# A change to a kernel

A Trainium2 kernel in raw Bass. Each change is traced through the code before it is run; then its result is given, and at the end why.

## The inputs

From the reference program:

~~~python
D_MODEL = 1024
BATCH = 1
SEQ = 512
DEPTH = 2
DEC_BATCH = 8
DEC_SEQ = 8
PAST_LEN = 2048
PAGE_SIZE = 128
HEAD_DIM = 64
N_MIXERS = 4
H_A = D_MODEL // (N_MIXERS * HEAD_DIM)
H_B = D_MODEL // (N_MIXERS * HEAD_DIM)
H_C = D_MODEL // (N_MIXERS * HEAD_DIM)
H_D = D_MODEL // (N_MIXERS * HEAD_DIM)
MIX_WIDTH = (H_A + H_B + H_C + H_D) * HEAD_DIM
DK_B = HEAD_DIM // 2
GLA_RANK = 16
GLA_TAU = 16.0
CHUNK = 64
Q_BLOCK = 128
ROPE_THETA = 500000.0
ROPE_DIMS = HEAD_DIM // 4
DILATIONS = ((128, 1), (512, 4), (2048, 16))
MAX_WINDOW = 2048
SB_BIAS_INIT = -6.0
D_FF = 2 * D_MODEL
EPS = 1e-6
PROJ_SIZES = (
    H_A * HEAD_DIM, H_A * HEAD_DIM, H_A * HEAD_DIM, H_A, H_A, H_A * HEAD_DIM,
    H_B * DK_B, H_B * DK_B, H_B * HEAD_DIM, H_B * HEAD_DIM, GLA_RANK,
    H_C * HEAD_DIM, H_C * HEAD_DIM, H_C * HEAD_DIM,
    H_D * HEAD_DIM, H_D * HEAD_DIM, H_D * HEAD_DIM,
)
N_IN = sum(PROJ_SIZES)
kernel_name = "hybrid_mlstm_gla_dilated_stickbreak_decoder_step"
~~~

The reference program's inputs, by name, type and shape:

~~~text
x_prompt: float32 [1, 512, 1024]
x_sample: float32 [8, 8, 1024]
cache_sb_k: float32 [2, 160, 128, 4, 64]
cache_sb_v: float32 [2, 160, 128, 4, 64]
page_table: int32 [8, 16]
cache_win_k: float32 [2, 8, 2048, 4, 64]
cache_win_v: float32 [2, 8, 2048, 4, 64]
state_mlstm_c: float32 [2, 8, 4, 64, 64]
state_mlstm_n: float32 [2, 8, 4, 64]
state_mlstm_m: float32 [2, 8, 4]
state_gla_s: float32 [2, 8, 4, 32, 64]
g_ffn1_pre: float32 [2, 1024]
w_ffn1_in: float32 [2, 1024, 4096]
w_ffn1_out: float32 [2, 2048, 1024]
g_ffn1_post: float32 [2, 1024]
g_mix_pre: float32 [2, 1024]
w_in: float32 [2, 1024, 3352]
b_ig: float32 [2, 4]
b_fg: float32 [2, 4]
g_head_a: float32 [2, 256]
w_gla_a2: float32 [2, 16, 128]
b_gla_a: float32 [2, 128]
g_head_b: float32 [2, 256]
b_sb: float32 [2, 4]
w_out: float32 [2, 1024, 1024]
g_mix_post: float32 [2, 1024]
g_ffn2_pre: float32 [2, 1024]
w_ffn2_in: float32 [2, 1024, 4096]
w_ffn2_out: float32 [2, 2048, 1024]
g_ffn2_post: float32 [2, 1024]
~~~

## The kernel

This version passes the check below. Parts that the changes do not touch are left out, as marked.

~~~python
from contextlib import ExitStack, contextmanager
import math
import numpy as np
import concourse.bass as bass
from concourse import mybir
ALU = mybir.AluOpType
ACT = mybir.ActivationFunctionType
AX = mybir.AxisListType
F32 = mybir.dt.float32
I32 = mybir.dt.int32
F32R = mybir.dt.float32r
D_MODEL = 1024
SEQ = 512
DEPTH = 2
DEC_BATCH = 8
DEC_SEQ = 8
# ... lines 17 to 20 left out
HD = 64
H = 4
DK_B = HD // 2
RANK = 16
TAU = 16.0
CHUNK = 64
D_FF = 2 * D_MODEL
EPS = 1e-6
ROPE_HALF = HD // 8
# ... lines 30 to 32 left out
P = 128
KC = D_MODEL // P
W4 = H * HD
NS = DEC_BATCH * DEC_SEQ
NT = SEQ + NS
PT_TILES = SEQ // P
TILES = PT_TILES + 1
ROWS = [P] * PT_TILES + [NS]
HALF = NT // 2
# ... lines 42 to 46 left out
NEAR = DILATIONS[1][0]
FAR_TILES = (PAST_LEN - NEAR) // (2 * P)
WIN_TILES = FAR_TILES + NEAR // P
UT = 4
SG = 4
# ... lines 52 to 54 left out
PARTS = ((slice(0, P), slice(0, PT_TILES)), (slice(0, NS), slice(PT_TILES, TILES)))
# ... lines 56 to 74 left out
    rs, rh, rq = p // (H * DEC_SEQ), p // DEC_SEQ % H, p % DEC_SEQ
# ... lines 76 to 116 left out
        S = dict(**{s: st.enter_context(nc.semaphore(f"{name}_{s}")) for s in sems.split()})
        st2 = ExitStack()
        def sb(n, shape, dt=F32):
            return st.enter_context(nc.sbuf_tensor(f"{name}_{n}", shape, dt))
# ... lines 121 to 132 left out
def stepper(eng, sem):
    n = [0]
    def step(ins):
        n[0] += 1
        ins.then_inc(sem, 1)
        eng.wait_ge(sem, n[0])
    return step
def layer_row(w, l):
    return w[bass.ds(l, 1), :].rearrange("o n -> (o n)").partition_broadcast(P)
# ... lines 142 to 145 left out
SLOT = 2048
Y_SUM, X_SUM = 6, 7
LAST_BANK = X_SUM
# ... lines 149 to 171 left out
    (_, src, width), = BLOCKS[0][1]
# ... lines 173 to 179 left out
    return dict(sq=sb("y_sq", [P, 2, HALF]), t=sb("t", [P, HALF]), tmp=sb("tmp", [P, 2, HALF]),
                xsq=sb("x_sq", [P, 4, HALF]))
# ... lines 182 to 202 left out
    f, half, _ = units[q]
# ... lines 204 to 218 left out
        dve.tensor_tensor(acc, acc, F["sq"][:, q % 2], ALU.add).then_inc(S["y_added"], 1)
# ... lines 220 to 222 left out
    f, half, _ = last_unit(kind)
    bank = E["ps"][:, LAST_BANK, 0:HALF]
# ... lines 225 to 229 left out
    dve.tensor_tensor(acc, acc, F["sq"][:, 0], ALU.add).then_inc(S["y_added"], 1)
# ... lines 231 to 251 left out
def fin_vector(dve, E, S, F, N, tiles, low=True, behind=None):
# ... lines 253 to 256 left out
        dve.tensor_tensor(F["tmp"][:, n % 2], E["Y"][:, f, hs], E["inv"][:, hs], ALU.mult).then_inc(S["tmp_done"], 1)
# ... lines 258 to 260 left out
        dve.tensor_tensor(E["X"][:, f, hs], E["X"][:, f, hs], F["tmp"][:, n % 2], ALU.add).then_inc(S["x_new"], 1)
# ... lines 262 to 347 left out
    _, visits = out_plan(nk)
# ... lines 349 to 371 left out
        cols = slice(f * P % width, f * P % width + P)
# ... lines 373 to 448 left out
AQ, BQ, BK, CQ, DQ, AK, CK, DK = 0, 2, 3, 4, 6, 8, 8, 12
# ... lines 450 to 456 left out
GATE_ROWS = LOWRANK + RANK
QK_SCALE = HD ** -0.5
# ... lines 459 to 469 left out
        gate = sb("gate", [P, 4, HALF])
# ... lines 471 to 606 left out
                dve.tensor_tensor(gate[:, j, :], E["ps"][:, pair_of(i, j), 0:HALF], inv_x[:, half_of(j // 2)],
                                  ALU.mult).then_inc(S["scaled"], 1)
            def gated(i, j):
                dve.wait_ge(S["silu_done"], 4 * i + j + 1)
                dve.tensor_tensor(gate[:, j, :], gate[:, j, :], E["ps"][:, pair_of(i, j) + 1, 0:HALF],
                                  ALU.mult).then_inc(S["a_done"], 1)
# ... lines 613 to 646 left out
def project(nc, E, M, l, w_in, kind, side, early):
# ... lines 648 to 650 left out
    GATE_COL = W4
    BANKS = 6
    with stage(nc, "pr", sems) as (S, sb, block):
# ... lines 654 to 660 left out
        for b, (kind_, parts) in enumerate(BLOCKS):
# ... lines 662 to 860 left out
        def _(dve):
            def evict(u):
# ... lines 863 to 866 left out
                for rs, out, src, scale in copies(u):
                    if kind_ == "rows":
                        ins = dve.tensor_scalar(out, src, column(m), None, ALU.mult)
                    else:
                        ins = dve.scalar_tensor_tensor(out, src, scale, inv_x[rs, half_of(half)], ALU.mult, ALU.mult)
# ... lines 872 to 897 left out
def place(nc, name, at, shape, dt=F32):
    return nc.alloc_sbuf_tensor_at(name, shape, dt, offset=at)
def carve(region, at, shape):
    n = 1
    for x in shape[1:]:
        n *= x
    v = region[0:shape[0], at:at + n]
    if len(shape) == 2:
        return v
    names = "abcdef"[:len(shape) - 1]
    sizes = dict(zip(names, shape[1:]))
    return v.rearrange(f"p ({' '.join(names)}) -> p {' '.join(names)}", **sizes)
SBUF_END = 229344
ROOM = SBUF_END - 4 * (2 * KC * NT + 3 * 2 * SLOT)
ROOM_W = ROOM + 4 * 2 * KC * NT
# ... lines 913 to 918 stand in the diff
def part(S, prefix):
    return {n[len(prefix) + 1:]: x for n, x in S.items() if n.startswith(prefix + "_")}
def paced(last, weights):
    total, plan, seen = sum(weights), [], 0
    for w in weights:
# ... lines 924 to 955 stand in the diff
                dve.tensor_tensor(v, tmp[rs, a, ts], tmp[rs, b, ts], op).then_inc(S["rotated"], 1)
        yield
        for t, r in enumerate(ROWS):
            dve.wait_ge(S["turned_k"], t + 1)
            src = E["ps"][:, K_BANK, 0:2 * r].rearrange("p (k t) -> p k t", k=2)
            dve.tensor_copy(M["CKT"][0:HD, 0:H:2, tok(t)], src[0:HD])
            dve.tensor_copy(M["CKT"][HD:P, 1:H:2, tok(t)], src[HD:P]).then_inc(S["k_out"], 1)
            yield
# ... lines 964 to 975 stand in the diff
        pe.wait_ge(M["mx"]["ml_n_copied"], 2)
        for t, r in enumerate(ROWS):
            for at, bank, out, turned in ((0, Q_BANK, "q_out", "turned_q"), (W4, K_BANK, "k_out", "turned_k")):
                if t >= 1:
                    pe.wait_ge(S[out], t)
                for pair in range(2):
                    mm = pe.transpose(E["ps"][:, bank, pair * r:(pair + 1) * r],
                                      M["CQK"][:r, t, at + pair * P:at + (pair + 1) * P], E["ident"][:r, :r])
# ... lines 984 to 1018 stand in the diff
        for pair in range(2):
            n = 2 * t + pair
            act.wait_ge(S["head_turned"], n + 1)
            act.activation(M["mixT"][:, chunk + pair, tok(t)], E["ps"][:, bank + n % 2, 0:r], ACT.Copy).then_inc(S["head_out"], 1)
    yield
def head_tensor(pe, E, S, h, bank):
# ... lines 1025 to 1027 left out
    for t, r in enumerate(ROWS):
        for pair in range(2):
            n = 2 * t + pair
            if n >= 2:
                pe.wait_ge(S["head_out"], n - 1)
            pe.transpose(E["ps"][:, bank + n % 2, 0:r], h[:r, t, pair * P:(pair + 1) * P],
# ... lines 1034 to 1043 stand in the diff
                       "n_turned n_copied")
def mlstm(nc, E, M, l, I, O, C, side):
    S = part(M["mx"], "ml")
    left = place(nc, "ml_left", LEFT, [P, LEFT_WORDS])
    room = left[:, 0:4 * NT]
    lines = place(nc, "ml_lines", ROOM, [P, 3072])
    small = iter(range(4 * NT, LEFT_WORDS))
    def sb(n, shape):
        at = [next(small) for _ in range(math.prod(shape[1:]))][0]
        return carve(left, at, shape)
    later = side["zw"][:].rearrange("p g n -> p (g n)")
    ig, fy, sp_, lf, lfc, floor, bsum, wrow, ws = (
        carve(room, k * NT, [H, NT]) if k < 4 else carve(lines, (k - 4) * NT, [H, NT]) for k in range(9))
    em, keep = carve(E["A"], 0, [H, NT]), M["keep"]
# ... lines 1058 to 1065 stand in the diff
    pair_last = place(nc, "ml_pair_last", SPARE + 4 * (512), [NS, DEC_BATCH // 2, P])
    m = place(nc, "ml_m", SPARE + 4 * (1024), [H, NT])
    arow = place(nc, "ml_arow", SPARE + 4 * (1024 + NT), [P, NT])
# ... lines 1069 to 1071 left out
    gain = carve(E["A"], 2 * NT + 512, [P, W4])
# ... lines 1073 to 1078 left out
    cols = sb("cols", [P, 3, TILES, H])
    ea_col = sb("ea_col", [NS, H])
    decay = sb("decay", [P, 4, H])
    den = sb("den", [P, TILES, H])
    den2 = sb("den2", [P, TILES, H])
    pn = sb("pn", [4 * H, P])
    np_ = sb("np", [H, HD])
    ps = E["ps"]
    AUX, QB, BC, SC, OUT, PS, SS, NB = 3, 2, 0, 1, (2, 3), 2, (0, 1), 0
# ... lines 1088 to 1090 left out
    U = len(units)
# ... lines 1092 to 1097 left out
    def sync_program(sp):
# ... lines 1099 to 1105 left out
        for q in range(4):
            sp.dma_start(n0[H * q:H * q + H, :].rearrange("p (j d) -> p j d", j=2), nv[q]).then_inc(S["state"], 16)
        cv = I["state_mlstm_c"][bass.ds(l, 1)].rearrange("o (q j) h d e -> j h (o d) q e", j=2)
# ... lines 1109 to 1115 stand in the diff
        sp.dma_start(O["p_mlstm_c"][bass.ds(l, 1)].rearrange("o b h d e -> d (o b h) e"), pc[:, :, 0:HD]).then_inc(M["ml_stored"], 16)
        n += 1
# ... lines 1118 to 1137 left out
        n += 5
        yield
# ... lines 1140 to 1146 stand in the diff
        yield
        dve.wait_ge(S["cleared"], 1)
        dve.wait_ge(S["bias"], 48)
# ... lines 1150 to 1176 left out
        for rs, ts in PARTS:
# ... lines 1178 to 1195 left out
        for rs, ts in PARTS:
            kv = M["KA"][rs, ts, :].rearrange("p t (h d) -> p t h d", h=H)
            step(dve.tensor_tensor(kv, kv, cols[rs, 1, ts, :].unsqueeze(3).to_broadcast(list(kv.shape)), ALU.mult))
        for h in range(H):
            dve.tensor_tensor(km[:, h], M["KA"][:NS, PT_TILES, h * HD:(h + 1) * HD].unsqueeze(1).to_broadcast(
# ... lines 1201 to 1206 stand in the diff
            r, w = ROWS[c], width(c)
            if u >= 2:
# ... lines 1209 to 1216 stand in the diff
        for h in range(H):
            dve.wait_ge(S["out_copied"], H)
            dve.tensor_tensor(c0[:, :, h, :], c0[:, :, h, :],
                              decay[:, :, h].unsqueeze(2).to_broadcast([P, 4, HD + 1]), ALU.mult).then_inc(S["s_state_added"], 1)
            dve.wait_ge(S["s_state_added"], 2 * h + 1)
            dve.wait_ge(S["s_state_done"], h + 1)
# ... lines 1223 to 1246 stand in the diff
        act.activation(sp_[:], fy[:], ACT.Abs).then_inc(S["act_to_dve"], 1)
        act.wait_ge(S["act_to_dve"], 1)
        act.activation(sp_[:], sp_[:], ACT.Exp, scale=-1.0).then_inc(S["act_to_dve"], 1)
# ... lines 1250 to 1262 left out
        for u, (h, c) in enumerate(units):
# ... lines 1264 to 1267 left out
            act.activation(ex[:r, u % 2, 0:w], ps[:r, BC, 0:w], ACT.Exp,
                           bias=cols[:r, 0, c, h:h + 1]).then_inc(S["weights_done"], 1)
# ... lines 1270 to 1276 left out
            yield
        yield
# ... lines 1279 to 1292 stand in the diff
        yield
        yield
        pe.wait_ge(S["exps_done"], 3)
# ... lines 1296 to 1325 left out
        def outputs(u):
            h, c = units[u]
            r, bank = ROWS[c], OUT[h % 2]
# ... lines 1329 to 1371 left out
        yield
        pe.wait_ge(S["p_state_copied"], 1)
# ... lines 1374 to 1384 stand in the diff
def gla(nc, E, M, l, I, O, C, side):
    NCH = SEQ // CHUNK
    S = part(M["mx"], "gl")
    spent = M["RB"][:]
    s_state = carve(spent, 0, [P, DEC_BATCH, W4])
# ... lines 1390 to 1396 stand in the diff
    e1 = left(0, [P, NT])
    keep, low = mid, rest[0:RANK]
    qh, att = carve(room, 0, [P, 2, H * P]), carve(room, 1024, [P, 2, H * P])
    qh, att = (x.rearrange("p s (h t) -> p s h t", h=H) for x in (qh, att))
    kdt, s_qi = carve(room, 2048, [P, TILES, P]), left(0, [P, DEC_BATCH, NS])
    state = place(nc, "gl_state", SPARE, [P, NCH + 1, W4])
# ... lines 1403 to 1406 left out
    head_cols = left(1344, [P, W4])
    req_tok = carve(spent, (DEC_BATCH + TILES) * W4, [P, DEC_BATCH, NS])
# ... lines 1409 to 1415 stand in the diff
    ps = E["ps"]
    PRE, ATT, KEYS, UPD, OUT = (2, 3), 0, 1, 2, 3
    S_UPD = (1, 2)
# ... lines 1419 to 1421 left out
    def sync_program(sp):
        sp.wait_ge(M["mx"]["ml_head_scaled"], len(PARTS))
# ... lines 1424 to 1440 stand in the diff
        sp.wait_ge(S["state_new"], NCH)
        for h in range(H):
# ... lines 1443 to 1449 left out
        for h in range(H):
            sp.dma_start(O["s_gla_s"][bass.ds(l, 1), :, h].rearrange("o r d e -> d (o r) e"),
                         s_state[h * DK_B:(h + 1) * DK_B, :, h * HD:(h + 1) * HD]).then_inc(M["gl_stored"], 16)
# ... lines 1453 to 1466 stand in the diff
                              ALU.add).then_inc(S["y_ready"], 1)
        dve.wait_ge(S["y_ready"], 2)
        yield
# ... lines 1470 to 1476 stand in the diff
                                (chunks(bsum)[1], chunks(mid)[1], chunks(rest)[1], DEC_SEQ)):
            shape = [P, v.shape[1], size]
            step(dve.tensor_tensor(mv, v, v[:, :, size // 2 - 1:size // 2].to_broadcast(shape), ALU.subtract))
            step(dve.tensor_tensor(rv, v[:, :, size - 1:size].to_broadcast(shape), v, ALU.subtract))
        step(dve.tensor_copy(whole[:, 0:NCH], bsum[:, CHUNK - 1:SEQ:CHUNK]))
# ... lines 1482 to 1487 stand in the diff
            dve.tensor_tensor(dst[:], M["TR"][:, x, :], e[:], ALU.mult).then_inc(S["factors_ready"], 1)
        dve.wait_ge(S["factors_ready"], 4)
        dve.wait_ge(S["exps_done"], 5)
        yield
        def spread_query(t):
# ... lines 1493 to 1495 left out
            dve.tensor_tensor(qh[:, t % 2, :, 0:r], qq[:, tok(t)].unsqueeze(1).to_broadcast([P, H, r]),
                              head[:].unsqueeze(2).to_broadcast([P, H, r]), ALU.mult).then_inc(S["query_ready"], 1)
        spread_query(0)
        spread_query(1)
# ... lines 1500 to 1505 stand in the diff
            dve.wait_ge(S["att_done"], t + 1)
            if t >= 2:
# ... lines 1508 to 1513 left out
            if t < PT_TILES:
                dve.wait_ge(S["update_done"], 2 * t + 2)
                for j in range(2):
                    c = 2 * t + j
                    step(dve.tensor_tensor(upd[:], ps[:, UPD, j * W4:(j + 1) * W4], head_cols[:], ALU.mult))
                    dve.scalar_tensor_tensor(state[:, c + 1, :], state[:, c, :], whole[:, c:c + 1], upd[:],
                                             ALU.mult, ALU.add).then_inc(S["state_new"], 1)
                    dve.wait_ge(S["state_new"], c + 1)
            else:
# ... lines 1523 to 1545 stand in the diff
        act.activation(sp_[:], y[:], ACT.Abs).then_inc(S["act_to_dve"], 1)
        act.wait_ge(S["act_to_dve"], 1)
        act.activation(sp_[:], sp_[:], ACT.Exp, scale=-1.0).then_inc(S["act_to_dve"], 1)
        act.wait_ge(S["act_to_dve"], 2)
        act.activation(sp_[:], sp_[:], ACT.Ln, bias=1.0).then_inc(S["act_to_dve"], 1)
# ... lines 1551 to 1580 stand in the diff
        yield
        pe.wait_ge(S["factors_ready"], 4)
        pe.wait_ge(M["mx"]["ro_q_out"], TILES)
# ... lines 1584 to 1631 left out
        for s in range(DEC_BATCH):
            if s >= 2:
                pe.wait_ge(S["s_state_new"], s - 1)
            pe.matmul(ps[:, S_UPD[s % 2], 0:W4], s_kd[:, s, :], M["BVG"][:NS, PT_TILES, 0:W4], start=True,
# ... lines 1636 to 1644 stand in the diff
PROMPT_UNITS = [(i, h, kind) for i in range(PT_TILES) for h in range(H) for kind in ("window", "stick")]
# ... lines 1646 to 1662 left out
    return dict(turn_at=turn_at, out_at=out_at, final_at=final_at, events=events, outs=outs, ticks=ticks,
                turned_units=sorted(range(len(PROMPT_UNITS)), key=lambda u: events["unit", u]),
                finals=sorted((k for k in events if k[0] == "final"), key=lambda k: events[k]))
PA_SEMS = ("consts scores_done z_ready negated row_ready abs_done exp_done ln_done f_done sum_done scanned a_ready "
           "masked turned turn_free out_done inverse rows_ready final_copied ones_ready stored out_weights")
def prompt_attention(nc, E, M, l, I, O, C, side):
    G = prompt_plan()
# ... lines 1670 to 1676 left out
    S = part(M["mx"], "pa")
    ps = E["ps"]
    region = place(nc, "pa_left", LEFT, [P, LEFT_WORDS])
    def left(at, shape):
        return carve(region, at, shape)
    win_mask = place(nc, "pa_win_mask", ROOM, [P, SEQ])
# ... lines 1683 to 1685 left out
    mx = left(513, [P, PT_TILES, H])
# ... lines 1687 to 1689 left out
    bias = left(896, [P, H])
# ... lines 1691 to 1713 left out
        for _ in PROMPT_STEPS:
# ... lines 1715 to 1823 left out
    def scalar_program(act):
        for t in range(G["ticks"]):
# ... lines 1826 to 1837 left out
            for i, kind in G["final_at"].get(t, ()):
                e, chunk = events["final", i, kind], 4 if kind == "window" else 6
# ... lines 1840 to 1861 left out
    return dict(sync=sync_program, tensor=tensor_program, scalar=scalar_program, vector=vector_program,
                load_ahead=load_ahead, release_pages=release_pages)
SLOTS = 4
# ... lines 1865 to 1871 stand in the diff
    passes, units, chunks = [], [], []
# ... lines 1873 to 1891 left out
        passes.append(dict(kind=kind, window=window, g=g, unit0=unit0, end=end, chunk0=first, chunks=len(groups),
                           row=nth["window"] if window else None))
# ... lines 1894 to 1942 left out
    return dict(passes=passes, units=units, chunks=chunks, turn_at=turn_at, value_at=value_at, ends=ends, ticks=ticks,
                events=events, scored=scored, valued=valued)
def sample_attention(nc, st, E, M, l, I, C):
    ps = E["ps"]
    DQT, DKT = M["TR"][:, DQ:DQ + 2, :], M["TR"][:, DK:DK + H, :]
    G = side_plan()
    passes, units, chunks = G["passes"], G["units"], G["chunks"]
    U, NP_ = len(units), len(G["passes"])
# ... lines 1951 to 1963 left out
    S = {s: st.enter_context(nc.semaphore(f"sa_{s}")) for s in sems.split()}
    def sb(n, shape, dt=F32):
        return st.enter_context(nc.sbuf_tensor(f"sa_{n}", shape, dt))
# ... lines 1967 to 1971 left out
    pT = place(nc, "sa_pT", ROOM + 4 * (2 * SLOTS * SG * W4), [P, 2, UT * P])
    kt = place(nc, "sa_kt", ROOM_W, [P, 2, 2, SG * P])
# ... lines 1974 to 1980 stand in the diff
    rows = place(nc, "sa_rows", ROOM_W + 38400, [P, W4])
    tiny = sb("tiny", [P, 8])
    one, b, bcol, mx, total = (carve(tiny, at, shape) for at, shape in (
# ... lines 1984 to 1996 left out
    def load_unit(sp, values, n):
        m, i, t = units[n]
        c = chunks[m]
        slot, sem = (vn[:, n % SLOTS], vsem[n % SLOTS]) if values else (keys_at(n), pagesem[n % SLOTS])
# ... lines 2001 to 2037 left out
    def sync_tick(sp, t):
        nc.disable_value_cache = True
        if t == 0:
            for n in range(SLOTS):
                load_unit(sp, True, n)
# ... lines 2043 to 2048 stand in the diff
                sp.wait_ge(S["out_units"], G["valued"]["unit", n])
# ... lines 2050 to 2317 left out
    spent = [("scores_done", max(G["scored"].values())), ("scanned", len(sticks))]
    for name, events, parity in (("turned_a", ev_a, 0), ("turned_b", ev_b, 1)):
        spent.append((name, max(events["p", c["m"]] for c in sticks if c["m"] % 2 == parity) + 1))
    return dict(S=S, zw=zw, spent=spent, ticks=G["ticks"], early_sync=early_sync, early_gpsimd=early_gpsimd,
# ... lines 2322 to 2329 stand in the diff
    seen, weights = dict.fromkeys(STEPS, 0), []
    for tag in ORDER:
# ... lines 2332 to 2334 left out
    plan = paced(side["ticks"], weights)
# ... lines 2336 to 2346 left out
    with nc.Block() as block:
        @block.sync
        def _(sp):
            weave(sp, "sync")
            parts["pa"]["load_ahead"](sp)
# ... lines 2352 to 2357 stand in the diff
        def _(pe):
            weave(pe, "tensor")
# ... lines 2360 to 2406 left out
def mixing(nc, E, l, I, O, C):
    with ExitStack() as ctx:
        def sb(n, shape, dt=F32):
            return ctx.enter_context(nc.sbuf_tensor(n, shape, dt))
        TR = ctx.enter_context(nc.sbuf_tensor("TR", [P, TR_TILES, NT], F32, side="right"))
        RB = ctx.enter_context(nc.sbuf_tensor("RB", [P, TILES * (5 * W4 + H * (HD + 1))], F32, side="right"))
        KV = TILES * H * (HD + 1)
        M = dict(
            TR=TR, gates=sb("gates", [GATE_ROWS, NT]), RB=RB,
            KA=carve(RB, 0, [P, TILES, W4]), AO=carve(RB, TILES * W4, [P, TILES, W4]),
            VA=carve(RB, 2 * TILES * W4, [P, TILES, H, HD + 1]),
            CV=carve(RB, 2 * TILES * W4 + KV, [P, TILES, W4]),
            DKV=carve(RB, 3 * TILES * W4 + KV, [P, TILES, 2 * W4]),
# ... lines 2420 to 2426 left out
            M["mx"] = {n: sem(n) for n in ("ml_bias", "ml_keep", "ro_consts")}
# ... lines 2428 to 2445 left out
                M["mx"].update({f"{tag}_{n}": sem(f"{tag}_{n}") for n in names.split() if f"{tag}_{n}" not in M["mx"]})
            mixers(nc, E, M, l, I, O, C, side)
            clear(nc, {**side["S"], **E["page_sems"], **M["mx"], "ml_stored": M["ml_stored"], "gl_stored": M["gl_stored"]})
# ... lines 2449 to 2542 left out
                    dve.tensor_copy(out, src).then_inc(S["dve_out"], 1)
# ... lines 2544 to 2604 left out
                    dve.tensor_copy(dst, src).then_inc(S["dve_out"], 1)
# ... lines 2606 to 2623 left out
def program(nc, I, O, C):
    with ExitStack() as ctx:
        def sb(n, shape, dt=F32):
            return ctx.enter_context(nc.sbuf_tensor(n, shape, dt))
        E = dict(
            x=sb("x", [P, TILES * D_MODEL]), room=ctx.enter_context(nc.sbuf_tensor("room", [P, 2 * KC * NT + 3 * 2 * SLOT], F32, side="right")),
            A=sb("A", [P, 4 * NT]), ident=sb("ident", [P, P]), mean=sb("mean", [P, P]), eps=sb("eps", [P, 1]),
# ... lines 2631 to 2633 left out
            ps=ctx.enter_context(nc.psum_tensor("ps", [P, 8, 512], F32)))
# ... lines 2635 to 2674 left out
    arrays, I, O, C = {}, {}, {}, {}
# ... lines 2676 to 2678 left out
        I[name] = nc.dram_tensor(f"in_{name}", a.shape, mybir.dt.from_np(a.dtype), kind="ExternalInput").ap()
# ... lines 2680 to 2682 left out
    for name, shape in OUTPUTS.items():
# ... lines 2684 to 2687 left out
~~~

## The check

Each version is built for the chip and then run in the instruction-level simulator with its race detector on. The run must end, and the outputs must be finite and agree with the reference within bounds. A version can fail by a data race, a semaphore race, a deadlock, NaN or inf, wrong values, a read of memory that it has not written, or a refusal by the build. The simulator fills memory that was never written with NaN and refuses most reads of bytes that still belong to an earlier tile. The race detector takes semaphore waits and drains, with what follows from them, as order. Queue order serves between TensorE's matmuls and transposes, except in the row-tile case below; on another engine it does not order a compute instruction's write after an earlier compute instruction's read, whatever the distance. It also counts as data races, when nothing orders them, two engines on one PSUM bank and 32-partition quadrant, reads included; two matmuls from different row tiles of one tiling mode into one bank and quadrant; and two Pool instructions in which different Q7 cores both read or both write the same 16 partitions, the cores being counted from each operand's start partition. A wait on an engine's compute instruction covers its earlier compute instructions. Most reads of SBUF or PSUM bytes last written under another tensor's name are refused, padding included.

## Change 1, to the kernel above

~~~diff
--- before.py
+++ after.py
@@ -913,6 +913,7 @@
 TR_AT = ROOM - 4 * TR_TILES * NT
 RB_AT = (TR_AT - 4 * TILES * (5 * W4 + H * (HD + 1))) // 32 * 32
 SPARE = ROOM_W + 4 * 9856
+MASK_AT = ROOM_W + 27136
 LEFT_WORDS = 2976
 LEFT = (RB_AT - 4 * LEFT_WORDS) // 32 * 32
 EARLY_SLOTS = 3
@@ -924,32 +925,30 @@
         seen += w
         plan.append(round(last * seen / total))
     return plan
-RO_SEMS = "consts dve_step turned_q turned_k q_out k_out dve_out rotated"
-RO_STEPS = [1] * (2 + TILES)
+RO_SEMS = "consts turned_q turned_k q_out k_out dve_out rotated"
+RO_STEPS = [0] * 3 + [1] * TILES
 def rotary(nc, E, M, l, O, C, side):
     S = part(M["mx"], "ro")
     cos, sin = M["cos"], M["sin"]
-    tmp = place(nc, "ro_tmp", ROOM + 4 * 1792, [P, 4, TILES, 2 * H, ROPE_HALF])
+    tmp = place(nc, "ro_tmp", MASK_AT, [P, 4, TILES, 2 * H, ROPE_HALF])
     Q_BANK, K_BANK = 0, 1
     def sync_program(sp):
         for _ in RO_STEPS:
             yield
     def vector_program(dve):
-        step = stepper(dve, S["dve_step"])
         dve.wait_ge(S["consts"], 32)
-        for rs, ts in PARTS:
-            for t in range(ts.start, ts.stop):
-                v = M["CQK"][rs, t, :].rearrange("p (h d) -> p h d", h=2 * H)
-                shape = [rs.stop, 2 * H, ROPE_HALF]
-                x1, x2 = v[:, :, 0:ROPE_HALF], v[:, :, ROPE_HALF:2 * ROPE_HALF]
-                for k, (x, f) in enumerate(((x1, cos), (x2, sin), (x1, sin), (x2, cos))):
-                    ins = dve.tensor_tensor(tmp[rs, k, t], x, f[rs, t, :].unsqueeze(1).to_broadcast(shape), ALU.mult)
-                    if k == 3:
-                        step(ins)
-                    else:
-                        ins.then_inc(S["dve_out"], 1)
-        yield
-        dve.wait_ge(S["dve_out"], 3 * TILES)
+        for t, r in enumerate(ROWS):
+            rs = slice(0, r)
+            if t == 2:
+                yield
+            v = M["CQK"][rs, t, :].rearrange("p (h d) -> p h d", h=2 * H)
+            shape = [r, 2 * H, ROPE_HALF]
+            x1, x2 = v[:, :, 0:ROPE_HALF], v[:, :, ROPE_HALF:2 * ROPE_HALF]
+            for k, (x, f) in enumerate(((x1, cos), (x2, sin), (x1, sin), (x2, cos))):
+                dve.tensor_tensor(tmp[rs, k, t], x, f[rs, t, :].unsqueeze(1).to_broadcast(shape),
+                                  ALU.mult).then_inc(S["dve_out"], 1)
+        yield
+        dve.wait_ge(S["dve_out"], 4 * TILES)
         for rs, ts in PARTS:
             for a, b, o, op in ((0, 1, 0, ALU.subtract), (2, 3, ROPE_HALF, ALU.add)):
                 v = M["CQK"][rs, ts, :].rearrange("p t (h d) -> p t h d", h=2 * H)[:, :, :, o:o + ROPE_HALF]
@@ -964,12 +963,14 @@
     def scalar_program(act):
         yield
         yield
+        yield
         for t, r in enumerate(ROWS):
             act.wait_ge(S["turned_q"], t + 1)
             act.activation(M["CQT"][:, :, tok(t)], E["ps"][:, Q_BANK, 0:2 * r].rearrange("p (k t) -> p k t", k=2),
                            ACT.Copy, scale=QK_SCALE).then_inc(S["q_out"], 1)
             yield
     def tensor_program(pe):
+        yield
         yield
         yield
         pe.wait_ge(S["rotated"], 4)
@@ -984,35 +985,21 @@
                 mm.then_inc(S[turned], 1)
             yield
     return dict(sync=sync_program, tensor=tensor_program, scalar=scalar_program, vector=vector_program)
-HEAD_SEMS = "squared ssq_done root_log root_done head_gated head_scaled head_turned head_out "
-def head_vector(dve, S, B, h, gate):
-    n = len(PARTS)
-    for rs, ts in PARTS:
-        dve.tensor_tensor(B["sq"][rs, ts], h[rs, ts], h[rs, ts], ALU.mult).then_inc(S["squared"], 1)
-    dve.wait_ge(S["squared"], n)
-    for rs, ts in PARTS:
-        dve.tensor_reduce(B["ssq"][rs, ts, :], B["sq"][rs, ts].rearrange("p t (h d) -> p t h d", h=H), AX.X,
-                          ALU.add).then_inc(S["ssq_done"], 1)
-    for rs, ts in PARTS:
-        dve.tensor_tensor(h[rs, ts], h[rs, ts], gate[rs, ts], ALU.mult).then_inc(S["head_gated"], 1)
+HEAD_SEMS = "squared ssq_done gate_gained head_gated root_log root_done head_scaled head_turned head_out "
+def head_vector(dve, S, views):
     yield
-    dve.wait_ge(S["head_gated"], n)
-    dve.wait_ge(S["root_done"], n)
-    for rs, ts in PARTS:
-        hv = h[rs, ts].rearrange("p t (h d) -> p t h d", h=H)
-        dve.tensor_tensor(hv, hv, B["ssq"][rs, ts, :].unsqueeze(3).to_broadcast(list(hv.shape)),
-                          ALU.mult).then_inc(S["head_scaled"], 1)
+    dve.wait_ge(S["root_done"], len(PARTS))
+    for out, x, root in views:
+        dve.tensor_tensor(out, x, root.unsqueeze(3).to_broadcast(list(x.shape)), ALU.mult).then_inc(S["head_scaled"], 1)
     yield
     yield
-def head_scalar(act, E, M, S, B, chunk, bank):
-    n = len(PARTS)
-    act.wait_ge(S["ssq_done"], n)
+def head_scalar(act, M, E, S, ssq, bias, chunk, bank):
     for rs, ts in PARTS:
-        act.activation(B["ssq"][rs, ts, :], B["ssq"][rs, ts, :], ACT.Ln, bias=E["eps"][rs, 0:1],
+        act.activation(ssq[rs, ts, :], ssq[rs, ts, :], ACT.Ln, bias=bias[rs, 0:1] if bias is not None else 0.0,
                        scale=1.0 / HD).then_inc(S["root_log"], 1)
-    act.wait_ge(S["root_log"], n)
+    act.wait_ge(S["root_log"], len(PARTS))
     for rs, ts in PARTS:
-        act.activation(B["ssq"][rs, ts, :], B["ssq"][rs, ts, :], ACT.Exp, scale=-0.5).then_inc(S["root_done"], 1)
+        act.activation(ssq[rs, ts, :], ssq[rs, ts, :], ACT.Exp, scale=-0.5).then_inc(S["root_done"], 1)
     yield
     yield
     for t, r in enumerate(ROWS):
@@ -1034,10 +1021,12 @@
                          E["ident"][:r, :r]).then_inc(S["head_turned"], 1)
     yield
 ML_STORES = 3 + 2 * H + 5
+GAIN_UNIT = 3
+TINY = 1e-36
 GL_STORES = 2 * H
 ML_UNITS = [(h, c) for h in range(H) for c in range(TILES)]
-ML_STEPS = [2, 2, 2, 2, 2, 2, 2] + [1] * (len(ML_UNITS) + 1) + [1] + [1] * H + [2, 1, 1, 1, 1]
-ML_SEMS = HEAD_SEMS + ("consts state bias keep gains dve_step cleared pe_step dve_to_act act_to_dve dve_to_pe "
+ML_STEPS = [2, 2, 2, 2, 2, 2, 2] + [1] * (len(ML_UNITS) + 1) + [1] + [1] * H + [2, 1, 1, 1]
+ML_SEMS = HEAD_SEMS + ("den_added gains_b consts state bias keep gains dve_step cleared pe_step dve_to_act act_to_dve dve_to_pe "
                        "exps_done cols_turned cols_copied n0_turned "
                        "query_bcast query_ready keys_ready bcast_done scores_done weights_done probs_done "
                        "out_whole out_copied p_state_done s_state_done s_state_added p_state_copied "
@@ -1058,8 +1047,9 @@
     ex, pr = carve(room, 0, [P, 2, SEQ]), carve(room, 1024, [P, 2, SEQ])
     km, qm = carve(lines, 0, [NS, H, DEC_BATCH, HD]), carve(lines, 2048, [P, H, 4, NS])
     qd = carve(E["A"], 2 * NT, [P, H, NS])
-    hA, sq = carve(room, 0, [P, TILES, W4]), carve(lines, 0, [P, TILES, W4])
-    HB = dict(sq=sq, ssq=sb("ssq", [P, TILES, H]))
+    hA = carve(room, 0, [P, TILES, W4])
+    ssq = sb("ssq", [P, TILES, H])
+    sq = carve(later, 2340, [P, TILES, HD])
     oc = carve(later, 0, [P, H, TILES * (HD + 1)]).rearrange("p h (t e) -> p h t e", t=TILES)
     c0 = carve(later, 1300, [P, 4, H, HD + 1])
     sel = place(nc, "ml_sel", SPARE, [P, H, P])
@@ -1109,7 +1099,10 @@
         for j in range(2):
             for h in range(H):
                 sp.dma_start(c0[j * HD:(j + 1) * HD, :, h, 0:HD], cv[j, h]).then_inc(S["state"], 16)
-        for _ in range(1, 6 + U + 1):
+        for k in range(1, 6 + U + 1):
+            if k == 6 + GAIN_UNIT + 3:
+                sp.wait_ge(S["gate_gained"], len(PARTS))
+                sp.dma_start(gain[:], layer_row(I["g_head_b"], l)).then_inc(S["gains_b"], 16)
             yield
         n = 0
         sp.wait_ge(S["p_state_copied"], 1)
@@ -1140,7 +1133,6 @@
         yield
         yield
         assert n == ML_STORES
-        yield
     def vector_program(dve):
         step = stepper(dve, S["dve_step"])
         dve.memset(arow[:], 0.0).then_inc(S["cleared"], 1)
@@ -1201,6 +1193,20 @@
                 [NS, DEC_BATCH, HD]), tok_req[:].unsqueeze(2).to_broadcast([NS, DEC_BATCH, HD]),
                 ALU.mult).then_inc(S["keys_ready"], 1)
         yield
+        def gained(gate, part, sem, which):
+            rs, ts = PARTS[part]
+            dve.wait_ge(sem, 16)
+            dve.tensor_tensor(gate[rs, ts, :], gate[rs, ts, :],
+                              gain[rs].unsqueeze(1).to_broadcast([rs.stop, ts.stop - ts.start, W4]),
+                              ALU.mult).then_inc(which["gate_gained"], 1)
+        def head_sums(h):
+            for n, (rs, ts) in enumerate(PARTS):
+                dve.wait_ge(S["squared"], h + 1)
+                dve.tensor_reduce(ssq[rs, ts, h], sq[rs, ts], AX.X, ALU.add).then_inc(S["ssq_done"], 1)
+            dve.wait_ge(S["gate_gained"], len(PARTS))
+            for rs, ts in PARTS:
+                hv = oc[rs, h, ts, 0:HD]
+                dve.tensor_tensor(hv, hv, M["AO"][rs, ts, h * HD:(h + 1) * HD], ALU.mult).then_inc(S["head_gated"], 1)
         for u, (h, c) in enumerate(units):
             dve.wait_ge(S["weights_done"], u + 1)
             dve.wait_ge(S["scores_done"], u + 1)
@@ -1209,8 +1215,15 @@
                 dve.wait_ge(S["pe_step"], u - 1)
             dve.tensor_tensor(pr[:r, u % 2, 0:w], ex[:r, u % 2, 0:w], ps[:r, SC, 0:w],
                               ALU.mult).then_inc(S["probs_done"], 1)
+            if u in (GAIN_UNIT, GAIN_UNIT + 1):
+                gained(M["AO"], u - GAIN_UNIT, S["gains"], S)
+            if u in (GAIN_UNIT + 8, GAIN_UNIT + 9):
+                gained(M["BVG"][:, :, W4:], u - GAIN_UNIT - 8, S["gains_b"], part(M["mx"], "gl"))
+            if h >= 1 and c == 2:
+                head_sums(h - 1)
             yield
         yield
+        head_sums(H - 1)
         dve.wait_ge(S["p_state_done"], 1)
         dve.tensor_copy(pc[:], ps[:HD, PS, 0:H * (HD + 1)].rearrange("p (h e) -> p h e", h=H)).then_inc(S["p_state_copied"], 1)
         yield
@@ -1223,24 +1236,18 @@
             dve.tensor_tensor(c0[:, :, h, :], c0[:, :, h, :],
                               ps[:, SS[h % 2], 0:4 * (HD + 1)].rearrange("p (q e) -> p q e", q=4), ALU.add).then_inc(S["s_state_added"], 1)
             yield
+        dve.wait_ge(S["ssq_done"], H * len(PARTS))
         for rs, ts in PARTS:
             dv = oc[rs, :, ts, HD].rearrange("p h t -> p t h")
-            step(dve.tensor_copy(den[rs, ts], dv))
-            step(dve.scalar_tensor_tensor(den2[rs, ts], den[rs, ts], -1.0, den[rs, ts], ALU.mult, ALU.max))
-            step(dve.tensor_tensor(den2[rs, ts], den2[rs, ts], cols[rs, 2, ts, :], ALU.max))
-            step(dve.reciprocal(den2[rs, ts], den2[rs, ts]))
-            for h in range(H):
-                nt = ts.stop - ts.start
-                step(dve.tensor_tensor(hA[rs, ts, h * HD:(h + 1) * HD], oc[rs, h, ts, 0:HD],
-                                       den2[rs, ts, h].unsqueeze(2).to_broadcast([rs.stop, nt, HD]), ALU.mult))
-        yield
-        dve.wait_ge(S["gains"], 16)
-        for rs, ts in PARTS:
-            nt = ts.stop - ts.start
-            step(dve.tensor_tensor(M["AO"][rs, ts, :], M["AO"][rs, ts, :],
-                                   gain[rs].unsqueeze(1).to_broadcast([rs.stop, nt, W4]), ALU.mult))
-        yield
-        yield from head_vector(dve, S, HB, hA, M["AO"])
+            step(dve.scalar_tensor_tensor(den[rs, ts], dv, -1.0, dv, ALU.mult, ALU.max))
+            step(dve.tensor_tensor(den[rs, ts], den[rs, ts], cols[rs, 2, ts, :], ALU.max))
+            step(dve.scalar_tensor_tensor(den2[rs, ts], den[rs, ts], HD * EPS, den[rs, ts], ALU.mult, ALU.mult))
+            dve.scalar_tensor_tensor(ssq[rs, ts, :], den2[rs, ts], TINY, ssq[rs, ts, :], ALU.max,
+                                     ALU.add).then_inc(S["den_added"], 1)
+        yield
+        dve.wait_ge(S["head_gated"], H * len(PARTS))
+        yield from head_vector(dve, S, [(hA[rs, ts].rearrange("p t (h d) -> p h t d", h=H), oc[rs, :, ts, 0:HD],
+                                         ssq[rs, ts, :].rearrange("p t h -> p h t")) for rs, ts in PARTS])
     def scalar_program(act):
         yield
         act.wait_ge(S["dve_to_act"], 1)
@@ -1279,14 +1286,19 @@
         act.wait_ge(S["n_turned"], 1)
         act.activation(np_[:], ps[:H, NB, 0:HD], ACT.Copy).then_inc(S["n_copied"], 1)
         act.activation(pn[:], ps[:4 * H, NB, P:2 * P], ACT.Copy).then_inc(S["n_copied"], 1)
-        yield
-        yield from head_scalar(act, E, M, S, HB, 0, 2)
+        act.wait_ge(S["den_added"], len(PARTS))
+        yield from head_scalar(act, M, E, S, ssq, None, 0, 2)
     def copy_out(act, h):
         act.wait_ge(S["out_whole"], h + 1)
         act.activation(oc[:, h, 0:PT_TILES, :],
                        ps[:, OUT[h % 2], 0:PT_TILES * (HD + 1)].rearrange("p (t e) -> p t e", t=PT_TILES), ACT.Copy)
         act.activation(oc[:NS, h, PT_TILES, :],
                        ps[:NS, OUT[h % 2], PT_TILES * (HD + 1):TILES * (HD + 1)], ACT.Copy).then_inc(S["out_copied"], 1)
+        act.wait_ge(S["out_copied"], h + 1)
+        if h >= 1:
+            act.wait_ge(S["ssq_done"], h * len(PARTS))
+        act.activation(sq[:, 0:PT_TILES], oc[:, h, 0:PT_TILES, 0:HD], ACT.Square)
+        act.activation(sq[:NS, PT_TILES], oc[:NS, h, PT_TILES, 0:HD], ACT.Square).then_inc(S["squared"], 1)
     def tensor_program(pe):
         yield
         yield
@@ -1374,11 +1386,10 @@
         pe.wait_ge(S["s_state_added"], 2 * H)
         pe.transpose(ps[:H, NB, 0:HD], pc[:, :, HD], E["ident"][:HD, :HD])
         pe.transpose(ps[:4 * H, NB, P:2 * P], c0[:, :, :, HD].rearrange("p q h -> p (q h)"), E["ident"][:]).then_inc(S["n_turned"], 1)
-        yield
         yield from head_tensor(pe, E, S, hA, 2)
     return dict(sync=sync_program, tensor=tensor_program, scalar=scalar_program, vector=vector_program)
-GLA_STEPS = [1, 2, 2, 2, 2, 1] + [2] * TILES + [1, 1, 1, 1] + [1, 1, 1, 1]
-GL_SEMS = HEAD_SEMS + ("consts params states cleared dve_step low_ready pre_done pre_out y_ready act_to_dve "
+GLA_STEPS = [1, 2, 2, 2, 1, 1, 1] + [2] * TILES + [1, 1, 1, 1] + [1, 1, 1]
+GL_SEMS = HEAD_SEMS + ("consts params states cleared s_cleared dve_step low_ready pre_done pre_out y_ready act_to_dve "
                        "sums_ready exps_done factors_ready query_ready att_done att_ready keys_turned keys_ready "
                        "update_done state_new out_done out_copied s_query_ready s_keys_ready s_update_done "
                        "s_state_new")
@@ -1390,7 +1401,7 @@
     region = place(nc, "gl_left", LEFT, [P, LEFT_WORDS])
     def left(at, shape):
         return carve(region, at, shape)
-    HB = dict(sq=carve(spent, DEC_BATCH * W4, [P, TILES, W4]), ssq=left(600, [P, TILES, H]))
+    sq, ssq = carve(spent, DEC_BATCH * W4, [P, TILES, W4]), left(1600, [P, TILES, H])
     hB = M["CQK"][:, :, 0:W4]
     room = place(nc, "gl_room", ROOM, [P, 3072])
     y, sp_, bsum, mid, rest = (carve(room, k * NT, [P, NT]) for k in range(5))
@@ -1409,7 +1420,6 @@
     tok_req = M["tok_req"]
     w2 = left(1856, [RANK, P])
     bias = left(1984, [P, 1])
-    gain = left(1600, [P, W4])
     whole = left(900, [P, NCH + DEC_BATCH])
     upd = left(512, [P, W4])
     s_kd = left(1856, [NS, DEC_BATCH, P])
@@ -1424,17 +1434,16 @@
         sp.wait_ge(M["mx"]["ro_rotated"], 4)
         sp.dma_start(w2[:], I["w_gla_a2"][bass.ds(l, 1)].rearrange("o r n -> (o r) n")).then_inc(S["params"], 16)
         sp.dma_start(bias[:], layer_col(I["b_gla_a"], l)).then_inc(S["params"], 16)
-        sp.dma_start(gain[:], layer_row(I["g_head_b"], l)).then_inc(S["params"], 16)
         for dst, n in ((keep, "keep_b"), (mask, "gla_mask"), (s_mask, "s_gla_mask"), (head, "gla_head"),
                        (head_cols, "gla_cols"), (req_tok, "request_tokens")):
             sp.dma_start(dst[:], C[n]).then_inc(S["consts"], 16)
         yield
         yield
-        sp.wait_ge(S["cleared"], 2)
+        sp.wait_ge(S["s_cleared"], 1)
         for h in range(H):
             sp.dma_start(s_state[h * DK_B:(h + 1) * DK_B, :, h * HD:(h + 1) * HD],
                          I["state_gla_s"][bass.ds(l, 1), :, h].rearrange("o r d e -> d (o r) e")).then_inc(S["states"], 16)
-        for _ in range(1, 10):
+        for _ in range(1, 11):
             yield
         sp.wait_ge(S["att_done"], TILES)
         M["load_prompt_consts"](sp)
@@ -1453,14 +1462,18 @@
         yield
         yield
         yield
-        yield
+    def clear_states(pool):
+        ml = part(M["mx"], "ml")
+        pool.wait_ge(ml["head_gated"], H * len(PARTS))
+        pool.wait_ge(ml["keys_ready"], H)
+        pool.wait_ge(ml["p_state_done"], 1)
+        pool.memset(s_state[:], 0.0).then_inc(S["s_cleared"], 1)
     def vector_program(dve):
         step = stepper(dve, S["dve_step"])
         dve.tensor_copy(low[:], M["gates"][LOWRANK:LOWRANK + RANK, :]).then_inc(S["low_ready"], 1)
         dve.memset(state[:, 0, :], 0.0).then_inc(S["cleared"], 1)
-        dve.memset(s_state[:], 0.0).then_inc(S["cleared"], 1)
-        yield
-        dve.wait_ge(S["params"], 48)
+        yield
+        dve.wait_ge(S["params"], 32)
         dve.wait_ge(S["pre_done"], 1)
         for half in range(2):
             dve.tensor_scalar(y[:, half * HALF:(half + 1) * HALF], ps[:, PRE[half], 0:HALF], bias[:, 0:1], None,
@@ -1470,7 +1483,6 @@
         dve.wait_ge(S["consts"], 16 * 6)
         dve.wait_ge(S["act_to_dve"], 3)
         step(dve.scalar_tensor_tensor(y[:], y[:], 0.0, sp_[:], ALU.min, ALU.subtract))
-        step(dve.tensor_scalar(y[:], y[:], 1.0 / TAU, None, ALU.mult))
         step(dve.tensor_tensor_scan(bsum[:], keep[:], y[:], 0.0, ALU.mult, ALU.add))
         yield
         for v, mv, rv, size in ((chunks(bsum)[0], chunks(mid)[0], chunks(rest)[0], CHUNK),
@@ -1482,6 +1494,8 @@
         dve.tensor_copy(whole[:, NCH:], bsum[:, SEQ + DEC_SEQ - 1:NT:DEC_SEQ]).then_inc(S["sums_ready"], 1)
         yield
         for n, (dst, x, e) in enumerate(((qi, BQ, y), (qq, BQ, e1), (kk, BK, mid), (kd, BK, rest))):
+            if n == 2:
+                yield
             if n == 0:
                 dve.wait_ge(M["ml_stored"], 16 * ML_STORES)
             dve.wait_ge(S["exps_done"], n + 1)
@@ -1500,6 +1514,13 @@
         dve.tensor_tensor(s_qi[:], qi[:, SEQ:NT].unsqueeze(1).to_broadcast([P, DEC_BATCH, NS]), req_tok[:],
                           ALU.mult).then_inc(S["s_query_ready"], 1)
         yield
+        def head_sums(t):
+            r = ROWS[t]
+            dve.wait_ge(S["squared"], t + 1)
+            dve.tensor_reduce(ssq[:r, t, :], sq[:r, t].rearrange("p (h d) -> p h d", h=H), AX.X,
+                              ALU.add).then_inc(S["ssq_done"], 1)
+            dve.wait_ge(S["gate_gained"], len(PARTS))
+            dve.tensor_tensor(hB[:r, t, :], hB[:r, t, :], M["BVG"][:r, t, W4:], ALU.mult).then_inc(S["head_gated"], 1)
         for t, r in enumerate(ROWS):
             dve.wait_ge(S["keys_turned"], t + 1)
             dve.tensor_copy(kdt[:r, t, :], ps[:r, KEYS, 0:P]).then_inc(S["keys_ready"], 1)
@@ -1523,23 +1544,21 @@
                 dve.wait_ge(S["keys_ready"], TILES)
                 dve.tensor_tensor(s_kd[:], kdt[:NS, PT_TILES, :].unsqueeze(1).to_broadcast([NS, DEC_BATCH, P]),
                                   tok_req[:].unsqueeze(2).to_broadcast([NS, DEC_BATCH, P]), ALU.mult).then_inc(S["s_keys_ready"], 1)
+            if t >= 1:
+                head_sums(t - 1)
             yield
         dve.wait_ge(S["out_done"], TILES)
         for s in range(DEC_BATCH):
             dve.wait_ge(S["s_update_done"], s + 1)
-            step(dve.tensor_tensor(upd[:], ps[:, S_UPD[s % 2], 0:W4], head_cols[:], ALU.mult))
-            dve.scalar_tensor_tensor(s_state[:, s, :], s_state[:, s, :], whole[:, NCH + s:NCH + s + 1], upd[:],
-                                     ALU.mult, ALU.add).then_inc(S["s_state_new"], 1)
-            dve.wait_ge(S["s_state_new"], s + 1)
+            dve.scalar_tensor_tensor(s_state[:, s, :], s_state[:, s, :], whole[:, NCH + s:NCH + s + 1],
+                                     ps[:, S_UPD[s % 2], 0:W4], ALU.mult, ALU.add).then_inc(S["s_state_new"], 1)
+            if s == 1:
+                head_sums(TILES - 1)
             if s % 2 == 1:
                 yield
-        for rs, ts in PARTS:
-            nt = ts.stop - ts.start
-            step(dve.tensor_tensor(M["BVG"][rs, ts, W4:], M["BVG"][rs, ts, W4:],
-                                   gain[rs].unsqueeze(1).to_broadcast([rs.stop, nt, W4]), ALU.mult))
-        yield
-        dve.wait_ge(S["out_copied"], TILES)
-        yield from head_vector(dve, S, HB, hB, M["BVG"][:, :, W4:])
+        dve.wait_ge(S["head_gated"], TILES)
+        yield from head_vector(dve, S, [(v, v, ssq[rs, ts, :]) for rs, ts, v in (
+            (rs, ts, hB[rs, ts].rearrange("p t (h d) -> p t h d", h=H)) for rs, ts in PARTS)])
     def scalar_program(act):
         yield
         act.wait_ge(S["y_ready"], 2)
@@ -1551,30 +1570,35 @@
         yield
         yield
         act.wait_ge(S["sums_ready"], 1)
-        act.activation(y[:], bsum[:], ACT.Exp).then_inc(S["exps_done"], 1)
-        act.activation(e1[:], mid[:], ACT.Exp).then_inc(S["exps_done"], 1)
+        act.activation(y[:], bsum[:], ACT.Exp, scale=1.0 / TAU).then_inc(S["exps_done"], 1)
+        act.activation(e1[:], mid[:], ACT.Exp, scale=1.0 / TAU).then_inc(S["exps_done"], 1)
+        yield
         act.wait_ge(S["exps_done"], 2)
-        act.activation(mid[:], mid[:], ACT.Exp, scale=-1.0).then_inc(S["exps_done"], 1)
-        act.activation(rest[:], rest[:], ACT.Exp).then_inc(S["exps_done"], 1)
-        act.activation(whole[:], whole[:], ACT.Exp).then_inc(S["exps_done"], 1)
+        act.activation(mid[:], mid[:], ACT.Exp, scale=-1.0 / TAU).then_inc(S["exps_done"], 1)
+        act.activation(rest[:], rest[:], ACT.Exp, scale=1.0 / TAU).then_inc(S["exps_done"], 1)
+        act.activation(whole[:], whole[:], ACT.Exp, scale=1.0 / TAU).then_inc(S["exps_done"], 1)
         yield
         yield
         yield
         for t, r in enumerate(ROWS):
             act.wait_ge(S["out_done"], t + 1)
             act.activation(hB[:r, t, :], ps[:r, OUT, 0:W4], ACT.Copy).then_inc(S["out_copied"], 1)
+            act.wait_ge(S["out_copied"], t + 1)
+            act.activation(sq[:r, t], hB[:r, t, :], ACT.Square).then_inc(S["squared"], 1)
             yield
-        for _ in range(5):
+        for _ in range(4):
             yield
-        yield from head_scalar(act, E, M, S, HB, 2, 2)
+        act.wait_ge(S["ssq_done"], TILES)
+        yield from head_scalar(act, M, E, S, ssq, E["eps"], 2, 2)
     def tensor_program(pe):
         yield
-        pe.wait_ge(S["params"], 48)
+        pe.wait_ge(S["params"], 32)
         pe.wait_ge(S["low_ready"], 1)
         pe.wait_ge(M["mx"]["ml_head_out"], 2 * TILES)
         for half in range(2):
             mm = pe.matmul(ps[:, PRE[half], 0:HALF], w2[:], low[:, half * HALF:(half + 1) * HALF], start=True, stop=True)
         mm.then_inc(S["pre_done"], 1)
+        yield
         yield
         yield
         yield
@@ -1636,9 +1660,8 @@
                       stop=True).then_inc(S["s_update_done"], 1)
             if s % 2 == 1:
                 yield
-        yield
         yield from head_tensor(pe, E, S, hB, 2)
-    return dict(sync=sync_program, tensor=tensor_program, scalar=scalar_program, vector=vector_program)
+    return dict(clear_states=clear_states, sync=sync_program, tensor=tensor_program, scalar=scalar_program, vector=vector_program)
 PROMPT_SCORE, PROMPT_TURN, PROMPT_OUT = (0,), (1,), ((2,), (3,))
 PZ, PF = 5, 2
 PROMPT_STEPS = [i + 1 for i in range(PT_TILES) for _ in range(2 * H)] + [2] * 5
@@ -1865,7 +1888,7 @@
 SCORE_BANKS = (6,)
 OUT_BANK = 7
 TURN_A, TURN_B = (4,), (5,)
-MASK_TICK, QUERY_TICK = 6, 32
+MASK_TICK, QUERY_TICK = 24, 32
 Z_SLOTS = 2
 SIDE_ORDER = (("stick", 0), ("stick", 1), ("window", 0), ("window", 1))
 def side_plan():
@@ -1974,7 +1997,7 @@
     zs = place(nc, "sa_zs", ROOM_W + 8192, [P, Z_SLOTS, UT * P])
     f = place(nc, "sa_f", ROOM_W + 12288, [P, Z_SLOTS, UT * P])
     zw = place(nc, "sa_zw", ROOM_W + 16384, [P, GROUPS, ROW])
-    win_mask = place(nc, "sa_win_mask", ROOM_W + 27136, [P, WIN_TILES * P])
+    win_mask = place(nc, "sa_win_mask", MASK_AT, [P, WIN_TILES * P])
     qb = place(nc, "sa_qb", ROOM_W + 32256, [P, NP_, 2, SG, H, DEC_SEQ])
     new_mask = (place(nc, "sa_new_mask", ROOM_W + 36352, [P, GROUPS, NS]), sb("stick_mask", [P, GROUPS, NS]))
     head_cols = place(nc, "sa_head_cols", ROOM_W + 37376, [P, W4])
@@ -2043,6 +2066,7 @@
             for dst, src in ((new_mask[0][:], "s_win_new"), (head_cols[:], "head_cols"), (gather[:], "gather_rows")):
                 sp.dma_start(dst, C[src]).then_inc(S["late_consts"], 16)
         if t == MASK_TICK:
+            sp.wait_ge(M["mx"]["ro_rotated"], 4)
             sp.dma_start(win_mask[:], C["s_win_mask"]).then_inc(S["mask_loaded"], 16)
         for m, n in G["value_at"].get(t, ()):
             if n is not None and n + SLOTS < U:
@@ -2322,8 +2346,8 @@
                 keys=[landed(False, U - SLOTS + x) for x in range(SLOTS)], sync=sync_tick, gpsimd=gpsimd_tick, tensor=tensor_tick, scalar=scalar_tick, vector=vector_tick)
 TICK_RATE = dict(ml=0.565, ro=0.3, gl=0.43, pa=0.222)
 STEPS = dict(ml=ML_STEPS, ro=RO_STEPS, gl=GLA_STEPS, pa=PROMPT_STEPS)
-ORDER = (["ml"] * 35 + ["ro", "ml", "ro", "ml", "gl", "ml"] + ["ro", "ro", "gl"] * 2 + ["ro"] + ["gl"] * 13
-         + ["pa", "gl"] * 3 + ["pa"] * (len(PROMPT_STEPS) - 3))
+ORDER = (["ml"] * 13 + ["ro", "ml"] * 3 + ["ml"] * 18 + ["ml", "ro", "ml", "gl", "ml"] + ["ro", "ro", "gl"] * 2
+         + ["gl"] * 13 + ["pa", "gl"] * 3 + ["pa"] * (len(PROMPT_STEPS) - 3))
 def mixers(nc, E, M, l, I, O, C, side):
     parts = dict(pa=prompt_attention(nc, E, M, l, I, O, C, side), ml=mlstm(nc, E, M, l, I, O, C, side),
                  ro=rotary(nc, E, M, l, O, C, side), gl=gla(nc, E, M, l, I, O, C, side))
@@ -2352,6 +2376,8 @@
         @block.gpsimd
         def _(pool):
             for t in range(side["ticks"]):
+                if t == plan[ORDER.index("gl")]:
+                    parts["gl"]["clear_states"](pool)
                 side["gpsimd"](pool, t)
             parts["pa"]["release_pages"](pool)
         @block.tensor
~~~

### Trace

1. The hunks in order.
   - MASK_AT = ROOM_W+27136 is new.
   - Rotary: tmp moves to MASK_AT, per-multiply waits go, one step is added, and `dve_out` runs to 4*TILES.
   - Head helpers: squares, sums and gating leave head_vector. It now multiplies by the root only.
   - Mixer mLSTM: `sq` moves to later[2340]. `gains_b` reloads `gain`. Gating is done in place in `oc`. The denominator is folded into ssq. ACT makes the squares.
   - GLA: ssq goes to left(1600), its gain is gone, Pool clears s_state, 1/TAU moves into the Exp scales, and the sample update drops upd and head_cols.
   - Side: MASK_TICK becomes 24 with a wait on `ro_rotated`. ORDER is re-woven and Pool calls clear_states.

2. Space at MASK_AT. tmp is 4*5*8*8 = 1280 words, 5120 bytes, so it ends at 27136+5120 = 32256, where `sa_qb` starts. win_mask has WIN_TILES = 6+4 = 10, also 1280 words. Can the mask DMA overwrite tmp early? `sp.wait_ge(M["mx"]["ro_rotated"], 4)` needs all four final operations, which are the last readers of tmp. Every tmp row read is written first: tiles 0..3 on 128 rows, tile 4 on 64.

3. Rotary counts. There are four increments per tile over five tiles, 20, and the wait is 4*TILES = 20. The in-place writes of CQK follow that wait, so both the RAW on tmp and the WAR on x1/x2 are covered. Steps: tiles 0,1; tiles 2..4; rotation; then five turns, which makes 8. RO_STEPS has 3+5 = 8. ORDER has ro 3+1+4 = 8.

4. Could sync at tick 24 hold back work that rotation needs? The third ro entry follows 15 ml entries of weight 14+8 = 22. At rate 0.565 that is about 12 ticks, ahead of 24. The lines that form the weights are left out, but the margin is wide.

5. ml steps: 7+21+1+4+4 = 37, and ORDER has 13+3+18+1+1+1 = 37. Vector tail: denominator, wait, scale, empty. ACT roots come before the scale and the copies two steps after the roots, which matches. The first ro turn needs `ml_n_copied` 2, made at ml step 34, and ORDER puts that step directly ahead of it.

6. gains. `gained` at u=3 and u=4 waits `gains` 16. The original load is in left-out lines, so its place is not shown. The reload sits at k = 12, whose body runs at step 13, the step of u=6, and it waits `gate_gained` 2, so both readers of `gain` are finished. The uses at u=11,12 wait `gains_b` 16. `gain` in A is words 1664..1920, clear of qd at 1152..1408. The GLA gate columns W4: are disjoint from the values PE reads.

7. Squares in ml. `oc` ends at 1300, c0 at 2340, sq at 2340+320 = 2660. The zw region has (27136-16384)/4 = 2688 words, so sq fits. Whether left-out buffers use words 2340..2660 is not shown. copy_out(h) waits `out_copied` h+1 before squaring. For h=1 it waits `ssq_done` 2, and for h=3 it waits 6, which protects the single sq slot. head_sums(h) waits `squared` h+1 before reducing and before writing oc, so ACT's reads of oc are finished.

8. Is there a cycle? head_sums(0) is at unit 7, (1,2), and needs copy_out(0), which needs unit 4's output. ACT's wait for `ssq_done` in copy_out(1) comes after unit 9. The dependencies point backwards. head_sums(3) comes after the loop. The call sites of copy_out are left out, so the final one is not traced.

9. Algebra. (o/den)*rsqrt(mean((o/den)^2)+eps) equals o*rsqrt(mean(o^2)+eps*den^2). The code adds HD*EPS*den^2 to the sum and scales by 1/HD. TINY/64 is about 1.6e-38, still a normal number, so Ln gets no zero. `ssq_done` 8 precedes the addition, `step` orders den and den2, and ACT waits `den_added` 2. `head_gated` 8 precedes the scale. The operands have three free dimensions, the same rank as before.

10. Pool clear. s_state is RB words 0..2048, over KA 0..1280 and part of AO 1280..2560. Readers: DVE of AO, covered by `head_gated` 8; DVE of KA, by `keys_ready` 4; PE of KA, by `p_state_done` 1, whose wait covers earlier PE instructions. The state DMA waits `s_cleared` 1. memset on SBUF is legal on Pool. The call is at the tick of the first gl entry, index 40, long after ml step 28 that meets its waits.

11. GLA steps: 7+5+4+3 = 19. Vector: low, y, scan, sums, two factor halves, queries, five tiles, four sample steps, three tail steps = 19. ORDER has 1+2+13+3 = 19. ACT: five tiles end at step 11, four yields reach 16, roots at 16, scale at 17, copies at 18. `params` is 32 at both printed waits, from two DMAs.

12. 1/TAU: scan, mid and rest are linear in y, and all five Exps carry ±1/TAU. mid is overwritten only after `exps_done` 2, so e1 has read it. `whole` is scaled too.

13. GLA squares. sq is RB 2048..3328, and req_tok starts at 3328. ACT reaches it only after `out_done`, well after PE's ml use of VA, and AO's reads precede `den_added`, which ACT waited for. The squares wait `out_copied` t+1, and the in-place gate waits `squared` t+1. Tile 4's sums come at s=1, and `ssq_done` 5 precedes Ln.

14. ssq at 1600..1620 replaces the old gain and is clear of upd at 512..768 and head_cols ending at 1600. It now lives until gl step 17, while pa steps 0 and 1 run. The pa_left addresses beyond 896 are mostly left out, so an overlap is neither shown nor excluded.

15. Sample update without the head mask: off-diagonal blocks become nonzero. `dve.wait_ge(S["out_done"], TILES)` comes first, so outputs used the old state. The stores take only rows h*DK_B with columns h*HD, the diagonal blocks, and the next layer clears again. The instruction has one PSUM input. PE reuses a bank after `s_state_new` s-1, so the dropped DVE self-wait protected only upd, now unused here.

16. oc is live longer, until `head_scaled`, inside the side's zw. The side's guard is left out. ACT has already waited on head turns that follow `head_scaled`, and the window queries start at tick 32, after ml's roughly 25 ticks.

17. No printed line gives a failure. The riskiest new access is the Pool memset over KA/AO, closed by `pool.wait_ge(ml["head_gated"], H * len(PARTS))` and its two companions. What remains are the unseen overlaps of steps 7 and 14 and the unseen call sites of step 8. The forecast is a pass.

Verdict before the run: it passes the check (chance of passing: 77 in 100).

### Result

The version passed the check. It also gave the right result on a Trainium2 chip.

## Why change 1 passed

A near version produced NaN or inf:

~~~text
NonfiniteError: dt.float32@gl_left_4254_set+600:[[2976, 128], [1, 16]]_acted has 132 nan elements, 6.4453125%
~~~

From that version to this one:

~~~diff
--- before.py
+++ after.py
@@ -1402,5 +1402,5 @@
     def left(at, shape):
         return carve(region, at, shape)
-    sq, ssq = carve(spent, DEC_BATCH * W4, [P, TILES, W4]), left(600, [P, TILES, H])
+    sq, ssq = carve(spent, DEC_BATCH * W4, [P, TILES, W4]), left(1600, [P, TILES, H])
     hB = M["CQK"][:, :, 0:W4]
     room = place(nc, "gl_room", ROOM, [P, 3072])
~~~

The change makes GLA's `ssq` long-lived. `head_sums(t - 1)` now writes it inside the tile loop, where prompt tiles also write `upd = left(512, [P, W4])`, words 512 to 767.

This version puts the 20 words of `ssq` at `left(1600, [P, TILES, H])`, 1600 to 1619. That space is free because the old `gain` is removed: `head_cols` ends before 1600 and `w2` starts at 1856.

The near version had `left(600, ...)`, inside `upd`. At t = 2 and t = 3, `step(dve.tensor_tensor(upd[:], ...))` overwrote sums already stored for tiles 0 and 1, words 600 to 607. Nothing overwrote those of tiles 2 and 3. `ACT.Ln` then took update values, some of them negative.

The message names `gl_left` at +600, 16 columns on 128 partitions, which is `ssq` for the four prompt tiles. Its 132 NaNs fit. Words 600 to 607 are `upd` columns 88 to 95, in head 1. If `head_cols` keeps only that head's 32 partitions, 256 words are nonzero, and about half are negative. Zeros elsewhere stay finite through the eps bias.

Before the change the sums came after every `upd` write, so sharing words was harmless. The deciding rule comes from the code: live ranges of buffers that share words in one hand-carved region must not overlap. Waits give order and cannot keep both values.

The trace in hindsight. The forecast was right. Step 14 decided it: it placed `ssq` at 1600 to 1620, "clear of upd at 512..768 and head_cols ending at 1600", and saw that its life had grown. It did not run the `upd` writes against the interleaved sums, which is what makes that separation necessary.

No step that the forecast rests on is found false. Step 1 is loose where it says that "per-multiply waits go": the old rotary code waited once per tile, on the multiply with `k == 3`. Steps 4, 6, 7, 8, 10, 14 and 16 lean partly on left-out lines: the tick weights, the load of `gain`, other users of `later`, the calls of `copy_out`, and the `pa_left` layout. The pass settles these doubts for the simulator. The chip run gave the right result, but proves no ordering by itself.

To carry over. When a reduction that ran after a loop is moved into it, list every scratch buffer the loop still writes, and check by word range that none covers the results now held across iterations.
